# Hybrid mLSTM and stick-breaking attention layer with gated output projection

A Trainium2 kernel in Tile, and a series of changes to it. Each change is traced through the code, then its result is given.

The kernel normalises `x`, keeps it transposed as a high part `hh` and a low part `hl`, and streams `w_in` through `Unit` objects whose weights are loaded into `stg`, split into `wh` and `wl`, and multiplied with three matmuls per product (`mm3`). The units run in the order in which `chan_group` and `tok_group` append them, with loads and splits issued `LOADS` and `AHEAD` units ahead. Attention heads are Python generators that start at the numbers in `SB_START` and `M_START`; each `yield` cuts a head into segments that are mixed with the unit work, and `defer` places a function a given number of steps later. Tiles share slots by tag as `BUFS` lists them. Tile orders reads and writes with semaphores and gives each tile a slot at its first write, so slot counts and queue order decide whether the program can run.

## The inputs

The reference program's inputs, by name, type and shape:

~~~text
x: float32 [1, 512, 1024]
norm_w: float32 [1024]
w_in: float32 [1024, 11272]
b_in: float32 [11272]
conv_w: float32 [4, 2048]
conv_b: float32 [2048]
mlstm_norm_w: float32 [1024]
sb_q_norm_w: float32 [128]
sb_k_norm_w: float32 [128]
w_proj_m: float32 [1024, 1024]
w_proj_s: float32 [1024, 1024]
w_out: float32 [1024, 1024]
~~~

## The kernel

This version passes the check below. Parts that the changes do not touch are left out, as marked.

~~~python
from contextlib import ExitStack
import concourse.bass as bass
import concourse.tile as tile
from concourse import mybir
from concourse._compat import with_exitstack
from concourse.masks import make_identity
F32 = mybir.dt.float32
FR = mybir.dt.float32r
BF = mybir.dt.bfloat16
AF = mybir.ActivationFunctionType
OP = mybir.AluOpType
D = 1024
T = 512
KT = 8
TB = 4
NQK = 18
EPS = 1e-6
C_MQ, C_MK, C_MV, C_MI, C_MF, C_MO, C_MZ = 0, 1024, 2048, 3072, 3076, 3080, 4104
C_SQ, C_SK, C_SV, C_SZ, C_GM, C_GS = 5128, 6152, 7176, 8200, 9224, 10248
SB_START = [10, 13, 16, 19, 30, 33, 35, 38]
M_START = [52, 56, 70, 76]
GATES_PREP, GATES_START = 3, 4
TURNED = {("q", 0), ("q", 1), ("k", 1)}
REST = {11, 16, 20, 23, 24, 32, 44, 64}
AHEAD, LOADS = 2, 4
@with_exitstack
def tile_hybrid_layer(
    ctx: ExitStack,
    tc: tile.TileContext,
    x: bass.AP,
    norm_w: bass.AP,
    w_in: bass.AP,
    b_in: bass.AP,
    conv_w: bass.AP,
    conv_b: bass.AP,
    mlstm_norm_w: bass.AP,
    sb_q_norm_w: bass.AP,
    sb_k_norm_w: bass.AP,
    w_proj_m: bass.AP,
    w_proj_s: bass.AP,
    w_out: bass.AP,
    out: bass.AP,
):
    nc = tc.nc
    xf = x.flatten_outer_dims()
    of = out.flatten_outer_dims()
    def pool(name, bufs=1, **k):
        return ctx.enter_context(tc.tile_pool(name=name, bufs=bufs, **k))
    cst = pool("cst")
    hp = pool("hp")
    sp = pool("sp")
    mp = pool("mp")
    tiny = pool("tiny", 4)
    psd = pool("psd", 4, space=bass.MemoryType.PSUM)
    psa = pool("psa", 4, space=bass.MemoryType.PSUM)
    ctx.enter_context(tc.manual_schedule())
    BUFS = {"stg": 3, "wh": 3, "wl": 3, "tmp": 2, "acc": 1, "om": 3, "P5": 2, "A": 4,
            "qk": 9, "vh": 5, "vl": 5, "y": 16, "brow": 1}
    MISC = {"om", "tmp", "acc", "brow", "stg"}
    def blk(tag, dt=F32, shape=(512,), name=None, p=128):
        where = mp if tag in MISC else sp
        return where.tile([p] + list(shape), dt, name=name or tag, tag=tag, bufs=BUFS[tag])
    def two(tag, dt=F32, name=None):
        t = blk(tag, dt, (2, 512), name=name)
        return t[:, 0, :], t[:, 1, :]
    def dense_ps():
        return psd.tile([128, 512], F32, name="dps", tag="dps")
    def att_ps():
        return psa.tile([128, 512], F32, name="aps", tag="aps")
    def mm3(ps, ah, al, bh, bl, first, last):
        nc.tensor.matmul(ps, ah, bh, start=first, stop=False)
        nc.tensor.matmul(ps, ah, bl, start=False, stop=False)
        nc.tensor.matmul(ps, al, bh, start=False, stop=last)
    def split(src, hi, lo):
        nc.scalar.activation(hi, src, AF.Copy)
        nc.vector.tensor_tensor(lo, src, hi.bitcast(F32), op=OP.subtract)
    class Unit:
# ... lines 78 to 87 left out
        def load(self, tag="stg"):
            self.st = blk(tag, shape=self.shape)
            nc.sync.dma_start(self.st, self.ap)
        def split(self):
            self.wh = blk("wh", FR, self.shape)
            self.wl = blk("wl", FR, self.shape)
            if self.by_dma:
                nc.scalar.activation(self.wh, self.st, AF.Copy)
                nc.scalar.activation(self.wl, self.st, AF.Copy, scale=-1.0)
                nc.gpsimd.dma_start(out=self.wl, in_=self.st, accum_op=OP.add)
            else:
                split(self.st, self.wh, self.wl)
    units = []
    def chan_group(src, c0, n, mov, evac, slow=None):
        for ct in range(n // 128):
            u = Unit(src, c0 + 128 * ct)
            def mm(half, u=u, ct=ct):
                if half == 0:
                    u.ps = dense_ps()
                for k in range(4 * half, 4 * half + 4):
                    mh, ml = mov(k)
                    mm3(u.ps, u.wh[:, k, :], u.wl[:, k, :], mh, ml, k == 0, k == KT - 1)
            u.mm = mm
            u.evac = lambda u=u, ct=ct: evac(ct, u.ps)
            u.slow = slow
            units.append(u)
    def tok_group(src, c0, sta, evac, first=False, b0=None, row=None):
        ps = [None] * TB
        n0 = len(units)
        def evacs(ps):
            rest = None
            for tb in range(TB):
                then = evac(tb, ps[tb])
                if rest:
                    rest()
                rest = then
            if rest:
                rest()
        if row is not None:
            later.setdefault(n0 + (0 if first else 2), []).append(lambda: row.append(bias_row(b0)))
        if first:
            for tb in range(TB):
                u = Unit(src, c0, 256 * tb)
                u.evac = lambda tb=tb: evac(tb, f_ps[tb])
                units.append(u)
            return
        for g in range(4):
            u = Unit(src, c0, 256 * g)
            def mm(half, u=u, g=g):
                for tb in (2 * half, 2 * half + 1):
                    if g == 0:
                        ps[tb] = dense_ps()
                    for i in range(2):
                        k = 2 * g + i
                        sh, sl = sta(k, tb)
                        mm3(ps[tb], sh, sl, u.wh[:, i, :], u.wl[:, i, :], k == 0, k == KT - 1)
            u.mm = mm
            u.heavy = g == 3
            u.evac = (lambda: evacs(ps)) if g == 3 else (lambda: None)
            units.append(u)
    def h_mov(k):
        return hh[:, k, :], hl[:, k, :]
    def h_sta(k, tb):
        ts = slice(tb * 128, (tb + 1) * 128)
        return hh[:, k, ts], hl[:, k, ts]
    later = {}
    now = [0]
    def defer(n, fn):
        later.setdefault(now[0] + n, []).append(fn)
    x_t = []
    def load_x(tb):
        xt = sp.tile([128, D], F32, name="x", tag="A", bufs=4)
        n = D // 2 if tb == 0 else D
        for c in range(0, D, n):
            nc.sync.dma_start(xt[:, c:c + n], xf[tb * 128:(tb + 1) * 128, c:c + n])
        x_t.append(xt)
    load_x(0)
    v_rows = blk("y", shape=(128,), p=98, name="v_rows")
    b_rows = blk("y", shape=(128,), p=56, name="b_rows")
    def rows(dst, lo, src, n):
        nc.sync.dma_start(dst[lo:lo + n, :], src.rearrange("(r p) -> r p", p=128))
    rows(v_rows, 0, norm_w, 8)
    ident = cst.tile([128, 128], F32, name="ident")
    make_identity(nc, ident)
    mhalf = cst.tile([128, 8], F32, name="mhalf")
    nc.gpsimd.memset(mhalf, -0.5)
    vec = cst.tile([128, 98], F32, name="vec")
    bvec = cst.tile([128, 56], F32, name="bvec")
    qkw = cst.tile([128, 1], F32, name="qkw")
    gbias = cst.tile([36, 1], F32, name="gbias")
    nw_t = cst.tile([128, 8], F32, name="nw_t")
    def norm_vec():
        vp = att_ps()
        nc.tensor.transpose(vp[:, 0:8], v_rows[0:8, :], ident[0:8, 0:8])
        nc.vector.tensor_copy(nw_t, vp[:, 0:8])
    def load_vecs():
# ... lines 184 to 191 left out
        rows(b_rows, 32, b_in[C_SZ:C_SZ + 3072], 24)
        nc.gpsimd.memset(gbias, 0.0)
        nc.sync.dma_start(gbias[0:4, :], b_in[C_MI:C_MI + 4].rearrange("(p o) -> p o", o=1))
        nc.sync.dma_start(gbias[32:36, :], b_in[C_MF:C_MF + 4].rearrange("(p o) -> p o", o=1))
    def turn_vecs():
        vp = att_ps()
        nc.tensor.transpose(vp[:, 0:98], v_rows, ident[0:98, 0:98])
        nc.tensor.transpose(vp[:, 98:154], b_rows, ident[0:56, 0:56])
        nc.vector.tensor_copy(vec, vp[:, 0:98])
        nc.vector.tensor_copy(bvec, vp[:, 98:154])
        nc.vector.scalar_tensor_tensor(qkw, vec[:, 96:97], 128 ** -0.5, vec[:, 97:98],
                                       op0=OP.mult, op1=OP.mult)
    def cw(j, ct):
        return vec[:, 8 + 16 * j + ct:9 + 16 * j + ct]
    def cb(ct):
        return vec[:, 72 + ct:73 + ct]
    def mnw(ct):
        return vec[:, 88 + ct:89 + ct]
    def bias(ct):
        return bvec[:, ct:ct + 1]
    hh = hp.tile([128, KT, T], FR, name="hh", tag="hh")
    hl = hp.tile([128, KT, T], FR, name="hl", tag="hl")
    def rstd(dst, ssq, n, eps):
        nc.gpsimd.tensor_scalar(dst, ssq, 1.0 / n, eps, op0=OP.mult, op1=OP.add)
        nc.gpsimd.tensor_tensor(dst, dst, mhalf[:, 0:dst.shape[1]], op=OP.pow)
    def x_scale(tb):
        xs = tiny.tile([128, 4], F32, name="xs", bufs=2)
# ... lines 219 to 221 left out
        if tb == 0:
            for i in range(2):
                c = slice(i * D // 2, (i + 1) * D // 2)
                nc.scalar.activation(junk[:, c], xn[:, c], AF.Square, accum_out=ssq[:, i:i + 1])
            nc.gpsimd.tensor_tensor(ssq[:, 0:1], ssq[:, 0:1], ssq[:, 1:2], op=OP.add)
        else:
            nc.scalar.activation(junk, xn, AF.Square, accum_out=ssq[:, 0:1])
        rstd(r, ssq[:, 0:1], D, EPS)
        nc.vector.tensor_scalar(xn, xn, r, None, op0=OP.mult)
    def x_turn(tb):
        ts = slice(tb * 128, (tb + 1) * 128)
        xn = x_t[tb]
        for g in range(2):
            ks = slice(4 * g, 4 * g + 4)
            tp = att_ps()
            for j in range(4):
                kt = g * 4 + j
                nc.tensor.transpose(tp[:, j * 128:(j + 1) * 128], xn[:, kt * 128:(kt + 1) * 128], ident)
            dh = hh[:, ks, ts]
            nc.vector.tensor_tensor(dh, tp.rearrange("p (k t) -> p k t", k=4),
                                    nw_t[:, ks].unsqueeze(2).to_broadcast([128, 4, 128]), op=OP.mult)
            for j in range(4):
                k = 4 * g + j
                nc.vector.scalar_tensor_tensor(hl[:, k, ts], tp[:, j * 128:(j + 1) * 128], nw_t[:, k:k + 1],
                                               hh[:, k, ts].bitcast(F32), op0=OP.mult, op1=OP.subtract)
    def bias_row(c0):
        b = blk("brow")
        nc.sync.dma_start(b, bass.AP(tensor=b_in.tensor, offset=b_in.offset + c0, ap=[[0, 128], [1, 512]]))
        return b
    y_s = [None] * 8
    y_m = [None] * 8
    done = set()
    class SbSet:
        def __init__(self, s):
            self.s = s
            self.raw = {"q": [], "k": []}
            self.r = []
            self.v = []
            self.tz = {"q": [], "k": []}
        def z_group(self):
            def evac(ct, ps):
                sg = blk("tmp")
                b = bias(32 + 4 * self.s + ct)
                nc.scalar.activation(sg, ps, AF.Sigmoid, bias=b)
                t = blk("y", name="ys")
                nc.vector.scalar_tensor_tensor(t, ps, b, sg, op0=OP.add, op1=OP.mult)
                y_s[4 * self.s + ct] = t
            chan_group(w_in, C_SZ + 512 * self.s, 512, h_mov, evac)
        def qk_group(self, name, c0):
            row = []
            half = []
            def evac(tb, ps):
                if tb % 2 == 0:
                    half.extend(two("qk", name=name + "raw"))
                t = half[tb]
                nc.vector.tensor_tensor(t, ps, row[0], op=OP.add)
                self.raw[name].append(t)
                def norm():
                    ssq = tiny.tile([128, 4], F32, name="ssq", bufs=2)
                    rr = tiny.tile([128, 8], F32, name="r" + name, bufs=8 if name == "q" else 4)
                    r = rr[:, 0:4]
                    junk = blk("acc", BF, (128,), name="sqj")
                    for h in range(4):
                        nc.scalar.activation(junk, t[:, h * 128:(h + 1) * 128], AF.Square,
                                             accum_out=ssq[:, h:h + 1])
                    rstd(r, ssq, 128, EPS)
                    if name == "q":
                        rn = rr[:, 4:8]
                        nc.gpsimd.tensor_scalar(rn, r, -1.0, None, op0=OP.mult)
                        self.r.append((r, rn))
                        if (name, self.s) in TURNED and tb == TB - 1:
                            defer(1, lambda: self.turn(name, 0))
                    else:
                        def scale():
                            for h in range(4):
                                hs = slice(h * 128, (h + 1) * 128)
                                nc.vector.tensor_scalar(t[:, hs], t[:, hs], r[:, h:h + 1], None, op0=OP.mult)
                            if tb == TB - 1:
                                if (name, self.s) in TURNED:
                                    self.turn(name, 0)
                                else:
                                    done.add(("k", self.s))
                        defer(1, scale)
                if tb < 2 or name == "q" and self.s == 0:
                    norm()
                else:
                    defer(1, norm)
            tok_group(w_in, c0 + 512 * self.s, h_sta, evac, name == "q" and self.s == 0, c0 + 512 * self.s, row)
        def turn(self, name, g):
            ty = sp.tile([128, 8, TB, 32], F32, name="ty", tag="A", bufs=4)
            for tb in range(TB):
                nc.vector.transpose(ty[:, :, tb, :],
                                    self.raw[name][tb][:, 256 * g:256 * g + 256].rearrange("p (x j) -> p x j", j=32))
            def move():
                tz = blk("qk", F32, (2, 4, 128), name="tz")
                self.tz[name].append(tz)
                src = ty.rearrange("p (h b) i j -> p b h (i j)", h=2)
                for b in range(4):
                    for a in range(4):
                        q = nc.gpsimd if self.s and a % 2 else nc.sync
                        q.dma_start(tz[32 * b:32 * b + 32, :, a, :], src[32 * a:32 * a + 32, b])
            defer(1, move)
            if g == 0:
                defer(1 if name == "k" else 2, lambda: self.turn(name, 1))
            elif name == "k":
                defer(3, lambda: done.add(("k", self.s)))
        def v_group(self):
            row = []
            def evac(tb, ps):
                t = blk("tmp")
                nc.vector.tensor_tensor(t, ps, row[0], op=OP.add)
                vh = blk("vh", FR, (576,))[:, 0:512]
                vl = blk("vl", FR)
                nc.scalar.activation(vh, t, AF.Copy)
                self.v.append((vh, vl))
                if tb == TB - 1:
                    done.add(("v", self.s))
                return lambda: nc.vector.tensor_tensor(vl, t, vh.bitcast(F32), op=OP.subtract)
            tok_group(w_in, C_SV + 512 * self.s, h_sta, evac, False, C_SV + 512 * self.s, row)
        def head(self, h):
            hs = slice(h * 128, (h + 1) * 128)
            tr = []
            for name in ("q", "k"):
                th, tl = own = two("qk", FR, name=name + "tt")
                if (name, self.s) in TURNED:
                    tp = self.tz[name][h // 2][:, h % 2].rearrange("p a (i j) -> p i a j", j=32)
                    th, tl = [x.rearrange("p (i a j) -> p i a j", a=4, j=32) for x in own]
                    if name == "q" and h % 2 == 0:
                        z = self.tz[name][h // 2]
                        nc.vector.tensor_scalar(z, z, qkw, None, op0=OP.mult)
                else:
                    tp = att_ps()
                    for tb in range(TB):
                        nc.tensor.transpose(tp[:, tb * 128:(tb + 1) * 128], self.raw[name][tb][:, hs], ident)
                if name == "q" and not (name, self.s) in TURNED:
                    nc.scalar.activation(th, tp, AF.Copy, scale=qkw)
                    nc.vector.scalar_tensor_tensor(tl, tp, qkw, th.bitcast(F32), op0=OP.mult, op1=OP.subtract)
                else:
                    split(tp, th, tl)
                tr.append(own)
            yield
            (qh, ql), (kh, kl) = tr
            a_all = sp.tile([128, 1280], F32, name="a_all", tag="A", bufs=4)
            a_t = [a_all[:, 64 * i * (i + 1):64 * (i + 1) * (i + 2)] for i in range(TB)]
            def score(i, zp):
                n = (i + 1) * 128
                ts = slice(i * 128, n)
                mm3(zp, qh[:, ts], ql[:, ts], kh[:, 0:n], kl[:, 0:n], True, True)
            def weigh(i, zp):
                n = (i + 1) * 128
                ts = slice(i * 128, n)
                r, rn = self.r[i]
                om = blk("om", shape=(516,))
                be = a_t[i]
                nc.scalar.activation(om[:, 0:n], zp, AF.Sigmoid, scale=rn[:, h:h + 1])
                nc.gpsimd.memset(om[:, n:n + 1], 1.0)
                nc.gpsimd.affine_select(out=om[:, ts], in_=om[:, ts], compare_op=OP.is_gt, fill=1.0,
                                        base=0, channel_multiplier=1, pattern=[[-1, 128]])
                nc.scalar.activation(be, zp, AF.Sigmoid, scale=r[:, h:h + 1])
                nc.gpsimd.affine_select(out=be[:, ts], in_=be[:, ts], compare_op=OP.is_gt, fill=0.0,
                                        base=0, channel_multiplier=1, pattern=[[-1, 128]])
                back = om[:, 0:n][:, ::-1]
# ... lines 384 to 390 left out
            weigh(0, z01[:, 0:128])
            yield
            slot = {}
            for j in range(TB):
                for i in range(j, TB):
                    slot[i, j] = len(slot)
            ay = sp.tile([128, 4, 10, 32], F32, name="ay", tag="A", bufs=4)
            def blocks(i):
                for j in range(i + 1):
                    nc.vector.transpose(ay[:, :, slot[i, j], :],
                                        a_t[i][:, j * 128:(j + 1) * 128].rearrange("p (a j) -> p a j", j=32))
            z2 = att_ps()
            score(2, z2[:, 0:384])
            blocks(3)
            blocks(0)
            weigh(1, z01[:, 128:384])
            weigh(2, z2[:, 0:384])
            yield
            for i in (1, 2):
                blocks(i)
            yield
            az = sp.tile([128, 4, 10, 32], F32, name="az", tag="P5", bufs=2)
            for b in range(4):
                for a in range(4):
                    q = nc.gpsimd if self.s else nc.sync
                    q.dma_start(az[32 * a:32 * a + 32, b, :, :], ay[32 * b:32 * b + 32, a, :, :])
                if b == 1:
                    yield
            yield
            yield
            while not ("v", self.s) in done:
                yield
            a_parts = {}
            def turn(js):
                n0, n1 = slot[js[0], js[0]], slot[TB - 1, js[-1]] + 1
                at = (n1 - n0) * 128
                ah, al = blk("y", FR, name="ath"), blk("y", FR, name="atl")
                split(az[:, :, n0:n1, :].rearrange("p b i j -> p i b j"),
                      *[x[:, 0:at].rearrange("p (i b j) -> p i b j", b=4, j=32) for x in (ah, al)])
                for j in js:
                    o, n = (slot[j, j] - n0) * 128, T - j * 128
                    a_parts[j] = ah[:, o:o + n], al[:, o:o + n]
            turn((0,))
            turn((1,))
            yield
            if self.s and h >= 2:
                yield
            op = att_ps()
            def apply(j):
                vh, vl = self.v[j]
                mm3(op[:, j * 128:], vh[:, hs], vl[:, hs], *a_parts[j], j == 0, j == TB - 1)
            apply(0)
            apply(1)
            turn((2, 3))
            yield
            if self.s and h >= 2:
                yield
            apply(2)
            apply(3)
            yield
            y = y_s[4 * self.s + h]
            nc.vector.tensor_tensor(y, op, y, op=OP.mult)
    NH = 4
    sel = cst.tile([128, NH, 128], FR, name="sel")
    rb2 = cst.tile([128, T], FR, name="rb2")
    c_lag = [cst.tile([128, TB, NH], F32, name=f"c_lag{k}") for k in range(TB)]
    em = cst.tile([128, TB, NH], F32, name="em")
    gst = blk("y", shape=(KT, 8), name="gst")
    wg_t = []
    def gates_fill():
        wg = blk("P5", FR, (KT, 128), name="wg")
        nc.gpsimd.memset(wg.bitcast(F32), 0.0)
        sel32 = blk("y", shape=(NH, 128), name="sel32", p=36)
        nc.gpsimd.memset(sel32, 1.0)
        for r in (slice(0, 4), slice(32, 36)):
            nc.gpsimd.affine_select(out=sel32[r], in_=sel32[r], compare_op=OP.is_equal, fill=0.0, base=0,
                                    channel_multiplier=1, pattern=[[-1, 4], [0, 128]])
        nc.gpsimd.memset(sel.bitcast(F32), 0.0)
        nc.gpsimd.memset(rb2.bitcast(F32), 0.0)
        wg_t.extend([wg, sel32])
    def gates_prep():
        wg, sel32 = wg_t
        for c in range(2):
            src = gst[:, :, 4 * c:4 * c + 4]
            nc.vector.tensor_copy(wg[:, :, 32 * c:32 * c + 4], src)
            nc.vector.tensor_tensor(wg[:, :, 64 + 32 * c:68 + 32 * c], src,
                                    wg[:, :, 32 * c:32 * c + 4].bitcast(F32), op=OP.subtract)
        nc.vector.tensor_copy(sel[0:4], sel32[0:4])
        nc.vector.tensor_copy(sel[32:36], sel32[32:36])
    def gates():
        def row(name, p=4):
            return blk("y", name=name, p=p)
# ... lines 483 to 491 left out
        gi = g2[0:4, :]
        yield
        fp = att_ps()
        for j in range(TB):
            nc.tensor.transpose(fp[:, 4 * j:4 * j + 4], g2[32:36, j * 128:(j + 1) * 128], ident[32:36, 32:36])
        def col(name):
            return tiny.tile([128, 16], F32, name=name, bufs=1)
# ... lines 499 to 502 left out
        nc.scalar.activation(w, u, AF.Sigmoid)
        yield
        nc.vector.tensor_scalar(w, u, 2.0, None, op0=OP.add)
        nc.vector.reciprocal(w, w)
# ... lines 507 to 513 left out
        nc.vector.scalar_tensor_tensor(f, f, 0.0, u, op0=OP.min, op1=OP.subtract)
        yield
        lp = att_ps()
        for j in range(TB):
            nc.tensor.transpose(lp[0:4, j * 128:(j + 1) * 128], f[:, 4 * j:4 * j + 4], ident)
        f = row("gl")
        nc.vector.tensor_copy(f, lp[0:4, :])
        yield
        m = row("gm")
        nc.vector.tensor_tensor_scan(m, f, gi, 0.0, op0=OP.add, op1=OP.max)
# ... lines 524 to 527 left out
        nc.vector.tensor_tensor_scan(b, msk, f, 0.0, op0=OP.mult, op1=OP.add)
        yield
        rb = row("gu")
        nc.vector.tensor_tensor(rb, b, m, op=OP.subtract)
# ... lines 532 to 542 left out
        nc.vector.memset(ones4, 1.0)
        yield
        tp = att_ps()
        for j in range(TB):
            js = slice(j * 128, (j + 1) * 128)
            nc.tensor.transpose(tp[:, 4 * j:4 * j + 4], c[:, js], ident[0:4, 0:4])
            nc.tensor.transpose(tp[:, 16 + 4 * j:20 + 4 * j], m[:, js], ident[0:4, 0:4])
        bb = att_ps()
        nc.tensor.matmul(bb[:, 0:16], ones4, bend.rearrange("p x h -> p (x h)"), start=True, stop=True)
        nc.vector.tensor_copy(c_lag[0], tp[:, 0:16].rearrange("p (j h) -> p j h", h=NH))
        nc.vector.tensor_copy(em, tp[:, 16:32].rearrange("p (j h) -> p j h", h=NH))
        bs = cst.tile([128, TB, NH], F32, name="bs")
        nc.vector.tensor_copy(bs, bb[:, 0:16].rearrange("p (j h) -> p j h", h=NH))
# ... lines 556 to 559 left out
    P_OFF = [0, 512, 896, 1152]
    class MPair:
        def __init__(self, p):
            self.p = p
            self.prev = lambda: None
            self.tr = {"q": [], "k": []}
            self.v = []
        def o_group(self):
            def evac(ct, ps):
                t = blk("y", name="ym")
                nc.scalar.activation(t, ps, AF.Sigmoid, bias=bias(16 + 4 * self.p + ct))
                y_m[4 * self.p + ct] = t
            chan_group(w_in, C_MO + 512 * self.p, 512, h_mov, evac)
        def z_group(self):
            def evac(ct, ps):
                sg = blk("tmp")
                b = bias(24 + 4 * self.p + ct)
                y = y_m[4 * self.p + ct]
                nc.scalar.activation(sg, ps, AF.Sigmoid, bias=b)
                nc.vector.scalar_tensor_tensor(sg, ps, b, sg, op0=OP.add, op1=OP.mult)
                nc.vector.scalar_tensor_tensor(y, sg, mnw(4 * self.p + ct), y, op0=OP.mult, op1=OP.mult)
            chan_group(w_in, C_MZ + 512 * self.p, 512, h_mov, evac)
        def qk_group(self, name, c0, o):
            def evac(ct, ps):
                ch = o + 4 * self.p + ct
                t = blk("tmp")
                nc.scalar.activation(t, ps, AF.Identity, bias=bias(ch))
                self.prev()
                acc = blk("acc")
                nc.vector.tensor_scalar(acc, t, cw(3, ch), cb(ch), op0=OP.mult, op1=OP.add)
                for j in (1, 2, 3):
                    nc.vector.scalar_tensor_tensor(acc[:, j:], t[:, 0:T - j], cw(3 - j, ch), acc[:, j:],
                                                   op0=OP.mult, op1=OP.add)
                self.prev()
                nc.scalar.activation(t, acc, AF.Sigmoid)
                def mult():
                    nc.vector.scalar_tensor_tensor(t, acc, 1.0 if name == "q" else 0.0625, t,
                                                   op0=OP.mult, op1=OP.mult)
                    def high():
                        th, tl = two("qk", FR, name="m%st" % name)
                        nc.scalar.activation(th, t, AF.Copy)
                        self.tr[name].append((th, tl))
                        def low():
                            nc.vector.tensor_tensor(tl, t, th.bitcast(F32), op=OP.subtract)
                            if ct == 3:
                                done.add(("m" + name, self.p))
                        self.prev = low
                    self.prev = high
                self.prev = mult
                if ct == 3 and name == "k":
                    def flush():
                        for _ in range(3):
                            self.prev()
                        self.prev = lambda: None
                    defer(1, flush)
            chan_group(w_in, c0 + 512 * self.p, 512, h_mov, evac, lambda: self.prev())
        def v_group(self):
            row = []
            def evac(tb, ps):
                t = blk("tmp", shape=(2, 256))
                nc.vector.tensor_tensor(t, ps.rearrange("p (h e) -> p h e", h=2),
                                        row[0].rearrange("p (h e) -> p h e", h=2), op=OP.add)
                vh = blk("vh", FR, (576,))
                vl = blk("vl", FR, (2, 256))
                nc.gpsimd.memset(vh[:, 256:258].bitcast(F32), 1.0)
                dh = vh[:, 0:516].rearrange("p (h e) -> p h e", h=2)[:, :, 0:256]
                nc.scalar.activation(dh, t, AF.Copy)
                self.v.append((vh, vl))
                return lambda: nc.vector.tensor_tensor(vl, t, dh.bitcast(F32), op=OP.subtract)
            tok_group(w_in, C_MV + 512 * self.p, h_sta, evac, False, C_MV + 512 * self.p, row)
        def head(self, h):
# ... lines 631 to 638 left out
            for j in range(TB):
                lo = j * 128
                w = w_all[:, P_OFF[j]:P_OFF[j] + T - lo]
                nc.gpsimd.affine_select(out=w[:, 0:128], in_=rbc[:, lo:lo + 128], compare_op=OP.is_ge,
                                        fill=-1e30, base=0, channel_multiplier=-1, pattern=[[1, 128]])
            yield
            if hd == 0:
                nc.scalar.activation(em, em, AF.Exp, scale=-1.0)
            for j in range(TB):
                lo = j * 128
                w = w_all[:, P_OFF[j]:P_OFF[j] + T - lo]
                for i in range(j, TB):
                    s = slice((i - j) * 128, (i - j + 1) * 128)
                    src = w[:, s] if i == j else rbc[:, i * 128:(i + 1) * 128]
                    nc.scalar.activation(w[:, s], src, AF.Exp, bias=c_lag[i - j][:, j, hd:hd + 1])
            yield
            p_all = [sp.tile([128, 1280], FR, name="p_all", tag="A", bufs=4) for _ in range(2)]
            pp = {}
# ... lines 657 to 672 left out
            score((0,))
            yield
            score((1,))
            score((2, 3))
            yield
            hns = blk("P5", shape=(TB, 256), name="hns")
            def num(i):
# ... lines 680 to 689 left out
                st = tiny.tile([128, 4], F32, name="hst", bufs=3)
# ... lines 691 to 695 left out
                rstd(r, ssq, 256, EPS)
                nc.gpsimd.tensor_tensor(r, r, dn, op=OP.mult)
                return lambda: nc.scalar.activation(hn, sum_v, AF.Copy, scale=r)
            ht = sp.tile([128, 8, TB, 32], F32, name="ht", tag="A", bufs=4)
            def turn(i):
                nc.vector.transpose(ht[:, :, i, :], hns[:, i, :].rearrange("p (x j) -> p x j", j=32))
            scale = [num(0), num(1)]
            for i in (2, 3):
                yield
                for fn in scale:
                    fn()
                if i == 3:
                    turn(0)
                    turn(1)
                scale = [num(i)]
            yield
            scale[0]()
            turn(2)
            yield
            turn(3)
            yield
            hz = sp.tile([128, 2, T], F32, name="hz", tag="A", bufs=4)
            src = ht.rearrange("p (d a) i j -> p a d (i j)", d=2)
            for a in range(4):
                for b in range(4):
                    nc.sync.dma_start(hz[32 * a:32 * a + 32, :, 128 * b:128 * b + 128],
                                      src[32 * b:32 * b + 32, a])
            yield
            yield
            for d in range(2):
                y = y_m[2 * hd + d].rearrange("p (i b j) -> p i b j", i=TB, b=4)
                z = hz[:, d, :].rearrange("p (b i j) -> p i b j", i=TB, b=4)
                nc.vector.tensor_tensor(y, z, y, op=OP.mult)
    sets = [SbSet(0), SbSet(1)]
    pairs = [MPair(0), MPair(1)]
    sets[0].qk_group("q", C_SQ)
    sets[0].qk_group("k", C_SK)
    sets[0].v_group()
    sets[0].z_group()
    sets[1].qk_group("q", C_SQ)
    sets[1].qk_group("k", C_SK)
    sets[1].z_group()
    sets[1].v_group()
    for p in pairs:
        p.o_group()
        p.z_group()
        if p.p:
            p.v_group()
        p.qk_group("q", C_MQ, 0)
        p.qk_group("k", C_MK, 8)
        if not p.p:
            p.v_group()
    gs_t, gm_t = [], []
    def gs_tile(ct):
        if ct < 4:
            tag = ("brow", "om", "om", "acc")[ct]
            gs_t.append(blk(tag, shape=(516 if tag == "om" else 512,), name="gs")[:, 0:512])
        elif ct % 2 == 0:
            gs_t.extend(two("qk", name="gs"))
        return gs_t[ct]
    def gm_tile(ct):
        if ct % 2 == 0:
            gm_t.extend(two("qk", name="gm"))
        return gm_t[ct]
    def gate_group(c0, o, tile_of):
        def evac(ct, ps):
            nc.scalar.activation(tile_of(ct), ps, AF.Sigmoid, bias=bias(o + ct))
        chan_group(w_in, c0, D, h_mov, evac)
    gate_group(C_GS, 48, gs_tile)
    gate_group(C_GM, 40, gm_tile)
# ... lines 766 to 768 left out
    def split_y(src, dst, k):
        th, tl = dst[k]
        split(src[k], th, tl)
    def y_early(k):
        def run():
            ysp[k] = (blk(*(("vl", FR) if k == 4 else ("vh", FR, (576,))), name="ysh")[:, 0:512],
                      blk(*(("vl", FR) if k < 4 else ("vh", FR, (576,))), name="ysl")[:, 0:512])
            split_y(y_s, ysp, k)
        return run
    def y_big():
        big["h"] = hp.tile([128, 8, T], FR, name="yh", tag="hh")
        big["l"] = hp.tile([128, 8, T], FR, name="yl", tag="hl")
    def y_late(src, dst, k, at):
        def run():
            if not big:
                y_big()
            dst[k] = big["h"][:, at, :], big["l"][:, at, :]
            split_y(src, dst, k)
        return run
    def y_own(k):
        def run():
            ymp[k] = blk("y", FR, name="ymh"), blk("y", FR, name="yml")
            split_y(y_m, ymp, k)
        return run
    def ps_evac(ct, ps):
        nc.vector.tensor_tensor(gs_t[ct], ps, gs_t[ct], op=OP.mult)
    chan_group(w_proj_s, 0, D, lambda k: ysp[k], ps_evac)
    merged = []
    mgl = []
    def pm_evac(ct, ps):
# ... lines 799 to 805 left out
        nc.scalar.activation(th, t, AF.Copy)
        merged.append((th, tl))
        if ct >= 4:
            a = gm_t[ct - 4]
# ... lines 810 to 812 left out
        if ct >= 4:
            nc.vector.tensor_tensor(a[:, 0:256], a[:, 0:256], a[:, 256:512], op=OP.subtract)
            nc.vector.tensor_tensor(a[:, 256:512], t[:, 0:256], g[:, 256:512], op=OP.subtract)
    chan_group(w_proj_m, 0, D, lambda k: ymp[k], pm_evac)
    n_proj = len(units)
    for un in units[n_proj - 8:]:
# ... lines 819 to 821 left out
    def s_turn(which, j):
        if not s_t:
            s_t[12] = hp.tile([128, 8, T], FR, name="s12", tag="hh")
            s_t[34] = hp.tile([128, 8, T], FR, name="s34", tag="hl")
        split(gs_t[4 + j] if which == 12 else gm_t[j], s_t[which][:, j, :], s_t[which][:, 4 + j, :])
    def w_load(name, g, tag):
        r, c = {"B11": (0, 0), "B12": (0, 512), "B21": (512, 0), "B22": (512, 512)}[name]
        where = mp if tag == "stg" else sp
        t = where.tile([128, 2, 512], F32, name=name, tag=tag, bufs=BUFS[tag])
        nc.sync.dma_start(t, w_out[r + 256 * g:r + 256 * g + 256, c:c + 512].rearrange("(k p) c -> p k c", p=128))
        raw[name, g] = t
    def slab(name, g, i):
        x = raw[name, g]
        return x[i] if isinstance(x, list) else x[:, i, :]
    def t3(g):
        d = raw["T3", g] = raw["B12", g]
        nc.vector.tensor_tensor(d, raw["B22", g], d, op=OP.subtract)
    def t2(g):
        raw["T2", g] = [blk("vl", name="t2") for _ in range(2)]
        for i in range(2):
            nc.vector.tensor_tensor(raw["T2", g][i], raw["T3", g][:, i, :], raw["B11", g][:, i, :], op=OP.add)
    def t1(g):
        raw["T1", g] = [blk("vh", shape=(576,), name="t1")[:, 0:512] for _ in range(2)]
        for i in range(2):
            nc.vector.tensor_tensor(raw["T1", g][i], raw["B22", g][:, i, :], raw["T2", g][i], op=OP.subtract)
    def t4(g):
        d = raw["T4", g] = raw["B21", g]
        for i in range(2):
            nc.vector.tensor_tensor(d[:, i, :], d[:, i, :], raw["T2", g][i], op=OP.subtract)
    def a_sta(k0, t0):
        return lambda k, tb: [m[:, t0 + 128 * tb:t0 + 128 * tb + 128] for m in merged[k0 + k]]
    def s_sta(which):
        o = 256 * ((which - 1) % 2)
        def sta(k, tb):
            c = slice(o + 128 * tb, o + 128 * tb + 128)
            t = s_t[12 if which <= 2 else 34]
            return t[:, k, c], t[:, 4 + k, c]
        return sta
    xr = {}
    def load_xr(first):
        for n, (g, tb) in enumerate([(0, 0), (0, 1), (1, 0), (1, 1), (1, 2), (1, 3), (0, 2), (0, 3)]):
            if n // 2 != first:
                continue
            tag = ["om", "om", "om", "acc", "tmp", "tmp", "brow", "vh"][n]
            t = blk(tag, shape=({"om": 516, "vh": 576}.get(tag, 512),), name="xr")[:, 0:512]
            nc.sync.dma_start(t, xf[tb * 128:(tb + 1) * 128, g * 512:(g + 1) * 512])
            xr[g, tb] = t
    bank = {}
    class Product:
        def __init__(self, p, sta, name, g, ps, tag=None, evac=None):
            self.p, self.sta, self.name, self.g, self.ps, self.tag = p, sta, name, g, ps, tag
            self.slow = None
            self.heavy = False
            self.evac = evac if g else lambda: None
        def load(self):
            if self.tag:
                w_load(self.name, self.g, self.tag)
# ... lines 879 to 887 left out
        def mm(self, tb):
            if self.g == 0:
                bank[self.p, tb] = self.ps()
            for i in range(2):
                k = 2 * self.g + i
                sh, sl = self.sta(k, tb)
                mm3(bank[self.p, tb], sh, sl, self.wh[:, i, :], self.wl[:, i, :], k == 0, k == 3)
    def add(g, tb, src, store=False, n=512):
        t = xr[g, tb]
        for c in range(0, 512, n):
            nc.vector.tensor_tensor(t[:, c:c + n], src[:, c:c + n], t[:, c:c + n], op=OP.add)
            if store:
                (nc.scalar if c else nc.sync).dma_start(
                    of[tb * 128:(tb + 1) * 128, g * 512 + c:g * 512 + c + n], t[:, c:c + n])
    def add_dma(g, tb, src):
        nc.gpsimd.dma_start(out=xr[g, tb], in_=src, accum_op=OP.add)
    u = []
    def p1():
        uu = blk("stg", shape=(2, 512), name="u")
        for tb in range(2):
            u.append(uu[:, tb, :])
            nc.scalar.activation(u[tb], bank[1, tb], AF.Copy)
            add_dma(0, tb, u[tb])
    def p2():
        for tb in range(2):
            add(0, tb, bank[2, tb], True)
    def p6():
        for tb in range(2):
            nc.vector.tensor_tensor(u[tb], u[tb], bank[6, tb], op=OP.add)
            add_dma(1, tb, u[tb])
    def p5():
        for tb in range(2):
            add(1, 2 + tb, bank[5, tb])
        for tb in range(2):
            add(1, tb, bank[5, tb])
    def p7():
        for tb in range(2):
            nc.vector.tensor_tensor(u[tb], u[tb], bank[7, tb], op=OP.add)
            add_dma(0, 2 + tb, u[tb])
        for tb in range(2):
            add(1, 2 + tb, u[tb], True)
    def p4():
        for tb in range(2):
            add(0, 2 + tb, bank[4, tb], True)
    def p3():
        for tb in range(2):
            add(1, tb, bank[3, tb], True, n=256 if tb else 512)
# ... lines 935 to 944 left out
    def at(c, fn, *a):
        later.setdefault(n_proj + c, []).append(lambda: fn(*a))
# ... lines 947 to 960 left out
    def first_split(i, low=None):
        u = units[i]
        his = two("qk", FR, name="fh")
        for j in range(2):
            hi, lo = his[j], blk("y", FR, name="fl")
            nc.scalar.activation(hi, u.st[:, j, :], AF.Copy)
            (low or nc.vector).tensor_tensor(lo, u.st[:, j, :], hi.bitcast(F32), op=OP.subtract)
            f_w.append((hi, lo))
# ... lines 969 to 980 left out
    def warm(n):
        for _ in range(n):
            nc.tensor.matmul(wp, idle[:, 0:128], idle, start=True, stop=True)
# ... lines 984 to 1026 left out
    N = len(units)
    count = {"loaded": 4, "ready": 4}
    def fetch(n):
        while count["loaded"] < min(N, n):
            units[count["loaded"]].load()
            count["loaded"] += 1
    def ahead(c):
        while count["ready"] < min(N, c + AHEAD + 1):
            fetch(count["ready"] + 1)
            units[count["ready"]].split()
            count["ready"] += 1
        fetch(c + LOADS + 1)
# ... lines 1039 to 1077 left out
_INS = ["x", "norm_w", "w_in", "b_in", "conv_w", "conv_b", "mlstm_norm_w",
        "sb_q_norm_w", "sb_k_norm_w", "w_proj_m", "w_proj_s", "w_out"]
_OUTS = [((1, 512, 1024), "float32")]
def kernel(**inputs):
# ... lines 1082 to 1088 left out
    for name in _INS:
        a = _np.ascontiguousarray(inputs[name])
        arrays[f"in_{name}_dram"] = a
        args.append(nc.dram_tensor(f"in_{name}_dram", a.shape, _mybir.dt.from_np(a.dtype), kind="ExternalInput").ap())
    for i, (shape, dtype) in enumerate(_OUTS):
        dt = _mybir.dt.from_np(_np.dtype(dtype))
        args.append(nc.dram_tensor(f"out_{i}_dram", shape, dt, kind="ExternalOutput").ap())
# ... lines 1096 to 1100 left out
~~~

## The check

Each version is built for the chip and then run in the instruction-level simulator with its race detector on. The run must end, and the outputs must be finite and agree with the reference within bounds. A version can fail by a data race (a PSUM bank conflict among them), a semaphore race, a deadlock, NaN or inf, wrong values, a read of memory that it has not written, or a refusal by the build. The simulator fills memory that was never written with NaN and refuses most reads of bytes that still belong to an earlier tile. Tile gives a tile its slot at its first write; tiles of one tag take their slots in the order in which the code first writes them, while other ready work may be reordered; a deadlock over slots is found when the kernel is built.

## Change 1, to the kernel above

~~~diff
--- before.py
+++ after.py
@@ -17,7 +17,7 @@
 EPS = 1e-6
 C_MQ, C_MK, C_MV, C_MI, C_MF, C_MO, C_MZ = 0, 1024, 2048, 3072, 3076, 3080, 4104
 C_SQ, C_SK, C_SV, C_SZ, C_GM, C_GS = 5128, 6152, 7176, 8200, 9224, 10248
-SB_START = [10, 13, 16, 19, 30, 33, 35, 38]
+SB_START = [10, 13, 16, 19, 31, 33, 36, 39]
 M_START = [52, 56, 70, 76]
 GATES_PREP, GATES_START = 3, 4
 TURNED = {("q", 0), ("q", 1), ("k", 1)}
@@ -412,8 +412,7 @@
             az = sp.tile([128, 4, 10, 32], F32, name="az", tag="P5", bufs=2)
             for b in range(4):
                 for a in range(4):
-                    q = nc.gpsimd if self.s else nc.sync
-                    q.dma_start(az[32 * a:32 * a + 32, b, :, :], ay[32 * b:32 * b + 32, a, :, :])
+                    nc.sync.dma_start(az[32 * a:32 * a + 32, b, :, :], ay[32 * b:32 * b + 32, a, :, :])
                 if b == 1:
                     yield
             yield
@@ -433,8 +432,6 @@
             turn((0,))
             turn((1,))
             yield
-            if self.s and h >= 2:
-                yield
             op = att_ps()
             def apply(j):
                 vh, vl = self.v[j]
@@ -443,11 +440,8 @@
             apply(1)
             turn((2, 3))
             yield
-            if self.s and h >= 2:
-                yield
             apply(2)
             apply(3)
-            yield
             y = y_s[4 * self.s + h]
             nc.vector.tensor_tensor(y, op, y, op=OP.mult)
     NH = 4
~~~

The change moves three of the second set's entries in `SB_START`, issues all `az` DMAs from `nc.sync`, and removes three `yield` points from `SbSet.head`. Two things are to be checked: whether every `y` and `P5` slot a head takes is released by instructions that can run first, and whether `az` DMAs waiting on the sync queue never hold back a load they depend on.

`BUFS` gives `y` 16 slots; eight `y_s` tiles and pair 0's four `y_m` tiles leave four. In a head, `turn((0,))` and `turn((1,))` take four, `apply(0)` and `apply(1)` free them, and `turn((2, 3))` takes two that `apply(2)` and `apply(3)` free two yields after `turn((0,))`. The starts 31, 33, 36 and 39 are at least two apart, so in `qk` the second set's four `tz` and two heads' `qtt` and `ktt` make at most 8 of 9. If the next head's `split` must wait for `y`, the release is TensorE work on parts already written, behind unit matmuls whose weights were split two units ahead. It needs nothing from the waiting head.

`P5` has two slots, and `turn((2, 3))`, the last read of `az`, stands four yields after its first write. The heads that reuse the slots start five (31 to 36) and six (33 to 39) steps later.

On the sync queue an `az` DMA waits for the `ay` transposes and this `P5` release, both earlier work. `fetch(c + LOADS + 1)` queues loads four units ahead, so the loads that work needs stand before the DMA.

Verdict: it passes the check.

Result: the version passed the check.

## Change 2, on top of change 1

This one passes the check and is taken as given; a later change starts from it.

~~~diff
--- before.py
+++ after.py
@@ -17,10 +17,10 @@
 EPS = 1e-6
 C_MQ, C_MK, C_MV, C_MI, C_MF, C_MO, C_MZ = 0, 1024, 2048, 3072, 3076, 3080, 4104
 C_SQ, C_SK, C_SV, C_SZ, C_GM, C_GS = 5128, 6152, 7176, 8200, 9224, 10248
-SB_START = [10, 13, 16, 19, 31, 33, 36, 39]
+SB_START = [10, 13, 16, 20, 26, 28, 32, 34]
 M_START = [52, 56, 70, 76]
 GATES_PREP, GATES_START = 3, 4
-TURNED = {("q", 0), ("q", 1), ("k", 1)}
+TURNED = {("q", 0, 0), ("q", 0, 1), ("q", 1, 0), ("q", 1, 1), ("k", 0, 1), ("k", 1, 1)}
 REST = {11, 16, 20, 23, 24, 32, 44, 64}
 AHEAD, LOADS = 2, 4
 @with_exitstack
@@ -257,7 +257,7 @@
             self.raw = {"q": [], "k": []}
             self.r = []
             self.v = []
-            self.tz = {"q": [], "k": []}
+            self.tz = {}
         def z_group(self):
             def evac(ct, ps):
                 sg = blk("tmp")
@@ -289,7 +289,7 @@
                         rn = rr[:, 4:8]
                         nc.gpsimd.tensor_scalar(rn, r, -1.0, None, op0=OP.mult)
                         self.r.append((r, rn))
-                        if (name, self.s) in TURNED and tb == TB - 1:
+                        if tb == TB - 1:
                             defer(1, lambda: self.turn(name, 0))
                     else:
                         def scale():
@@ -297,10 +297,8 @@
                                 hs = slice(h * 128, (h + 1) * 128)
                                 nc.vector.tensor_scalar(t[:, hs], t[:, hs], r[:, h:h + 1], None, op0=OP.mult)
                             if tb == TB - 1:
-                                if (name, self.s) in TURNED:
-                                    self.turn(name, 0)
-                                else:
-                                    done.add(("k", self.s))
+                                done.add(("k", self.s))
+                                defer(1, lambda: self.turn(name, 1))
                         defer(1, scale)
                 if tb < 2 or name == "q" and self.s == 0:
                     norm()
@@ -314,17 +312,20 @@
                                     self.raw[name][tb][:, 256 * g:256 * g + 256].rearrange("p (x j) -> p x j", j=32))
             def move():
                 tz = blk("qk", F32, (2, 4, 128), name="tz")
-                self.tz[name].append(tz)
+                self.tz[name, g] = tz
                 src = ty.rearrange("p (h b) i j -> p b h (i j)", h=2)
                 for b in range(4):
                     for a in range(4):
                         q = nc.gpsimd if self.s and a % 2 else nc.sync
                         q.dma_start(tz[32 * b:32 * b + 32, :, a, :], src[32 * a:32 * a + 32, b])
+            def weight():
+                z = self.tz[name, g]
+                nc.vector.tensor_scalar(z, z, qkw, None, op0=OP.mult)
             defer(1, move)
-            if g == 0:
-                defer(1 if name == "k" else 2, lambda: self.turn(name, 1))
-            elif name == "k":
-                defer(3, lambda: done.add(("k", self.s)))
+            if name == "q":
+                defer(3, weight)
+            if name == "q" and g == 0:
+                defer(2, lambda: self.turn(name, 1))
         def v_group(self):
             row = []
             def evac(tb, ps):
@@ -343,17 +344,14 @@
             tr = []
             for name in ("q", "k"):
                 th, tl = own = two("qk", FR, name=name + "tt")
-                if (name, self.s) in TURNED:
-                    tp = self.tz[name][h // 2][:, h % 2].rearrange("p a (i j) -> p i a j", j=32)
+                if (name, self.s, h // 2) in TURNED:
+                    tp = self.tz[name, h // 2][:, h % 2].rearrange("p a (i j) -> p i a j", j=32)
                     th, tl = [x.rearrange("p (i a j) -> p i a j", a=4, j=32) for x in own]
-                    if name == "q" and h % 2 == 0:
-                        z = self.tz[name][h // 2]
-                        nc.vector.tensor_scalar(z, z, qkw, None, op0=OP.mult)
                 else:
                     tp = att_ps()
                     for tb in range(TB):
                         nc.tensor.transpose(tp[:, tb * 128:(tb + 1) * 128], self.raw[name][tb][:, hs], ident)
-                if name == "q" and not (name, self.s) in TURNED:
+                if name == "q" and not (name, self.s, h // 2) in TURNED:
                     nc.scalar.activation(th, tp, AF.Copy, scale=qkw)
                     nc.vector.scalar_tensor_tensor(tl, tp, qkw, th.bitcast(F32), op0=OP.mult, op1=OP.subtract)
                 else:
@@ -733,12 +731,9 @@
     for p in pairs:
         p.o_group()
         p.z_group()
-        if p.p:
-            p.v_group()
+        p.v_group()
         p.qk_group("q", C_MQ, 0)
         p.qk_group("k", C_MK, 8)
-        if not p.p:
-            p.v_group()
     gs_t, gm_t = [], []
     def gs_tile(ct):
         if ct < 4:
~~~

## Change 3, on top of change 1

~~~diff
--- before.py
+++ after.py
@@ -17,10 +17,10 @@
 EPS = 1e-6
 C_MQ, C_MK, C_MV, C_MI, C_MF, C_MO, C_MZ = 0, 1024, 2048, 3072, 3076, 3080, 4104
 C_SQ, C_SK, C_SV, C_SZ, C_GM, C_GS = 5128, 6152, 7176, 8200, 9224, 10248
-SB_START = [10, 13, 16, 19, 31, 33, 36, 39]
+SB_START = [11, 13, 16, 20, 26, 28, 32, 34]
 M_START = [52, 56, 70, 76]
-GATES_PREP, GATES_START = 3, 4
-TURNED = {("q", 0), ("q", 1), ("k", 1)}
+GATES_PREP, GATES_START, GATES_SCAN = 3, 4, 35
+TURNED = {("q", 0, 0), ("q", 0, 1), ("q", 1, 0), ("q", 1, 1), ("k", 0, 0), ("k", 0, 1), ("k", 1, 1)}
 REST = {11, 16, 20, 23, 24, 32, 44, 64}
 AHEAD, LOADS = 2, 4
 @with_exitstack
@@ -51,6 +51,7 @@
     sp = pool("sp")
     mp = pool("mp")
     tiny = pool("tiny", 4)
+    dp = pool("dp", space=bass.MemoryType.DRAM)
     psd = pool("psd", 4, space=bass.MemoryType.PSUM)
     psa = pool("psa", 4, space=bass.MemoryType.PSUM)
     ctx.enter_context(tc.manual_schedule())
~~~

The change retimes `SB_START` in the version with fewer yields, adds `GATES_SCAN` and DRAM pool `dp`, and gives `TURNED` three-part keys without editing its tests. Two things are to be checked: whether the `qk` and `y` slots come free in code order at the new starts, and whether `qk_group` and `head` agree on which `q` and `k` tiles are produced and read.

Every printed test has the form `(name, self.s) in TURNED`; a two-part tuple never equals a three-part key, so all are false. `qk` then holds per set two raw tiles for `q` and two for `k`, plus a head's `qtt` and `ktt` until `score(2, z2[:, 0:384])`, two yields on. Starts are at least two apart, so two heads add four: 8 of 9. Between sets, set 0's four, two from unit 19 and two of the head at 20 again make 8.

Of 16 `y` slots, eight `y_s` and four `y_m` leave four. A head holds four parts, then two, and `apply(2)` stands two yields after `turn((0,))`. A `split` that waits is released by TensorE work that needs nothing from it. A `P5` slot is reused by a head that starts at least five steps later (11 to 16), after the four yields up to `turn((2, 3))`.

With the tests false, `qk_group` never defers `turn` and `head` never reads `tz`; both use `raw`, and `head` applies `qkw` itself. `k`'s `scale` runs at most two steps after its evac, and unit 23 to start 26 is three units, like 7 to 10 in the version it starts from. The diff adds no use of `GATES_SCAN` or `dp`.

Verdict: it passes the check.

Result: the version passed the check.

## Change 4, to the kernel above

~~~diff
--- before.py
+++ after.py
@@ -412,8 +412,7 @@
             az = sp.tile([128, 4, 10, 32], F32, name="az", tag="P5", bufs=2)
             for b in range(4):
                 for a in range(4):
-                    q = nc.gpsimd if self.s else nc.sync
-                    q.dma_start(az[32 * a:32 * a + 32, b, :, :], ay[32 * b:32 * b + 32, a, :, :])
+                    nc.sync.dma_start(az[32 * a:32 * a + 32, b, :, :], ay[32 * b:32 * b + 32, a, :, :])
                 if b == 1:
                     yield
             yield
@@ -433,8 +432,6 @@
             turn((0,))
             turn((1,))
             yield
-            if self.s and h >= 2:
-                yield
             op = att_ps()
             def apply(j):
                 vh, vl = self.v[j]
~~~

The change issues all `az` DMAs from `nc.sync` and removes the conditional `yield` before `op` is allocated in `SbSet.head`, keeping the later yields. Two things are to be checked: whether sync-queue `az` DMAs never wait on work that needs a load queued behind them, and whether the `y` slots of `ath` and `atl` are released in time for the next head's `turn`.

An `az` DMA waits for the `ay` transposes, done on VectorE before the preceding `yield`, and for a `P5` slot. Two `P5` slots serve the heads in turn. The removed `yield` ran only for `h >= 2`, so in heads 0 and 1 of the second set `turn((2, 3))` still stands four yields after the first write of `az`, and heads 2 and 3 start five steps later (30 to 35, 33 to 38). The release, the `split` in `turn((2, 3))`, is earlier work. It may wait for `y` slots that `apply` frees, and the unit matmuls that TensorE runs before that `apply` use weights that `fetch(c + LOADS + 1)` queued four units ahead, so on the sync queue those loads stand before the `az` DMA, and none behind it is needed.

For `y`, heads 2 and 3 now run `apply(0)`, `apply(1)` and `turn((2, 3))` one `yield` sooner. The four slots of the first two parts are held one `yield` less, and the last two for as many yields as before. Head 2's `apply(3)` now stands three yields after its `turn((0,))`, and head 3 starts three steps after head 2, so their overlap shrinks. Heads 0 and 1 keep their timing, and the demand on `y` never grows.

Verdict: it passes the check.

Result: the version passed the check.

## Change 5, on top of change 2

~~~diff
--- before.py
+++ after.py
@@ -316,7 +316,7 @@
                 src = ty.rearrange("p (h b) i j -> p b h (i j)", h=2)
                 for b in range(4):
                     for a in range(4):
-                        q = nc.gpsimd if self.s and a % 2 else nc.sync
+                        q = nc.gpsimd if a % 2 else nc.sync
                         q.dma_start(tz[32 * b:32 * b + 32, :, a, :], src[32 * a:32 * a + 32, b])
             def weight():
                 z = self.tz[name, g]
~~~

The change issues half of the first set's `tz` DMAs in `move` from `nc.gpsimd` instead of `nc.sync`, as the second set already does. Two things are to be checked: whether the gpsimd queue, which also carries `Unit.split`'s accumulating DMAs, keeps an order in which every wait can be met, and whether all sixteen transfers on both queues finish before `tz` is read or `ty`'s slot is reused.

In `move` the first write of a `tz` is `b = 0`, `a = 0`, still on `nc.sync`, which takes the `qk` slot. After the first `q` units, set 0's tiles are two raw `q`, two raw `k`, two `q` `tz` and one `k` `tz`; with head 0's `qtt` and `ktt` that is at most 9, the size of `qk`. The gpsimd DMAs also wait for `ty`, which VectorE transposed one step earlier by `defer(1, move)`. For `k`, the `rstd` behind those values is gpsimd work queued ahead of them. The accumulating DMA in `Unit.split` waits for `st` and ScalarE's `wl`, neither of which needs a `tz` DMA queued behind it. Each wait points to earlier work, so no circle forms.

The sixteen destinations `tz[32 * b:32 * b + 32, :, a, :]` are disjoint, eight per queue, so they need no mutual order. The Trainium skill's page "DMA: Bandwidth & Descriptors" says that only a full semaphore count shows that data has landed. Tile makes `weight` and `head` wait for all sixteen writes, and `ty`'s release depends on all its readers, whichever queue issued them.

Verdict: it passes the check.

Result: the version passed the check.
